# A change to a kernel

A Trainium2 kernel in raw Bass. Each change is traced through the code before it is run; then its result is given, and at the end why.

## The inputs

From the reference program:

~~~python
D_MODEL = 1024
BATCH = 1
SEQ = 512
DEPTH = 2
PLE_DIM = 256
A_HEADS = 8
A_HEAD_DIM = 64
IDX_HEADS = 4
IDX_DIM = 64
TOPK_MAX = 256
B_HEADS = 8
B_NOPE = 64
B_ROPE = 32
B_V = 64
Q_LORA = 384
KV_LORA = 256
C_CH = 512
CONV_W = 31
N_BRANCH = 3
BRANCH_W = 512
FF = (8 * D_MODEL + 3 * 256 - 1) // (3 * 256) * 256
ROPE_THETA = 10000.0
Q_BLOCK = 128
LN_EPS = 1e-5
RMS_EPS = 1e-6
ALPHA = (2 * DEPTH) ** 0.25
OUT_SCALE = (8 * DEPTH) ** -0.25
IN_SIZES = (A_HEADS * A_HEAD_DIM, A_HEAD_DIM, A_HEAD_DIM,
            IDX_HEADS * IDX_DIM, IDX_DIM, IDX_HEADS,
            Q_LORA, KV_LORA, B_ROPE,
            2 * C_CH,
            N_BRANCH * D_MODEL)
IN_SPLITS = tuple(int(v) for v in np.cumsum(IN_SIZES)[:-1])
N_IN = int(sum(IN_SIZES))
kernel_name = "hybrid_dsa_mla_conformer_deepnorm"
_drawn_inputs = setup_inputs
def setup_inputs(seed: int = 0) -> dict:
    key = jax.random.key(seed)
    ks = jax.random.split(key, 24)
    f32 = jnp.float32
    nrm = lambda k, shp, sc: jax.random.normal(k, shp, f32) * sc
    L, D = DEPTH, D_MODEL
    offset = jax.random.randint(ks[2], (BATCH, 1), 0, SEQ, dtype=jnp.int32)
    return {
        "x": nrm(ks[0], (BATCH, SEQ, D), 1.0),
        "p": nrm(ks[1], (DEPTH, BATCH, SEQ, PLE_DIM), 1.0),
        "positions": offset + jnp.arange(SEQ, dtype=jnp.int32)[None, :],
        "w_in": nrm(ks[3], (L, D, N_IN), D ** -0.5),
        "b_gate": nrm(ks[4], (L, N_BRANCH, D), 0.02),
        "q_norm_g": 1.0 + nrm(ks[5], (L, Q_LORA), 0.02),
        "w_uq": nrm(ks[6], (L, Q_LORA, B_HEADS * (B_NOPE + B_ROPE)), Q_LORA ** -0.5),
        "kv_norm_g": 1.0 + nrm(ks[7], (L, KV_LORA), 0.02),
        "w_ukv": nrm(ks[8], (L, KV_LORA, B_HEADS * (B_NOPE + B_V)), KV_LORA ** -0.5),
        "conv_w": nrm(ks[9], (L, CONV_W, C_CH), CONV_W ** -0.5),
        "conv_b": nrm(ks[10], (L, C_CH), 0.02),
        "conv_ln_g": 1.0 + nrm(ks[11], (L, C_CH), 0.02),
        "conv_ln_b": nrm(ks[12], (L, C_CH), 0.02),
        "w_branch": nrm(ks[13], (L, N_BRANCH, BRANCH_W, D), BRANCH_W ** -0.5 * OUT_SCALE),
        "w_out": nrm(ks[14], (L, D, D), D ** -0.5 * OUT_SCALE),
        "ln1_g": 1.0 + nrm(ks[15], (L, D), 0.02),
        "ln1_b": nrm(ks[16], (L, D), 0.02),
        "w_ffn_in": nrm(ks[17], (L, D, 2 * FF), D ** -0.5),
        "w_ffn_out": nrm(ks[18], (L, FF, D), FF ** -0.5 * OUT_SCALE),
        "w_ple_gate": nrm(ks[19], (L, D, D), D ** -0.5),
        "w_ple_proj": nrm(ks[20], (L, PLE_DIM, D), PLE_DIM ** -0.5 * OUT_SCALE),
        "ln2_g": 1.0 + nrm(ks[21], (L, D), 0.02),
        "ln2_b": nrm(ks[22], (L, D), 0.02),
    }
def setup_inputs(seed=0):
    import zlib
    import numpy as np
    out = dict(_drawn_inputs(seed))
    spreads = {}
    factors = {'b_gate': 8.0,
     'q_norm_g': 8.0,
     'w_uq': 3.286,
     'kv_norm_g': 8.0,
     'conv_b': 8.0,
     'conv_ln_g': 8.0,
     'conv_ln_b': 8.0}
    for name, (base, spread) in spreads.items():
        noise = np.random.default_rng([zlib.crc32(name.encode()), seed]).standard_normal(out[name].shape)
        drawn = base * np.exp(spread * noise) if base else spread * noise
        out[name] = __import__('jax').numpy.asarray(drawn.astype(out[name].dtype))
    for name, factor in factors.items():
        out[name] = (out[name] * factor).astype(out[name].dtype)
    return out
~~~

## The kernel

This version passes the check below. Parts that the changes do not touch are left out, as marked.

~~~python
from contextlib import ExitStack
import numpy as np
import concourse.bass as bass
from concourse import mybir
ALU = mybir.AluOpType
ACT = mybir.ActivationFunctionType
F32 = mybir.dt.float32
F32R = mybir.dt.float32r
I32 = mybir.dt.int32
P = 128
D = 1024
S = 512
L = 2
NT = S // P
DK = D // P
# ... lines 16 to 19 left out
BH, BN, BR, BV = 8, 64, 32, 64
BQ = BN + BR
# ... lines 22 to 25 left out
FK = FF // P
THETA = 10000.0
LN_EPS, RMS_EPS = 1e-5, 1e-6
ALPHA = float((2 * L) ** 0.25)
# ... lines 30 to 44 left out
TAKEN = -3e38
# ... lines 46 to 56 left out
T_PP = T_OUT + DK
T_R = T_PP + 4
NR, NG = 2, DK // 2
NS = NG + FK - NR
T_S = T_R + 2 * NR
T_FO = T_S + 2 * NS
PARTS = -(-FK // DK)
TILES = T_FO + PARTS * DK
# ... lines 65 to 78 left out
PAR, _at = {}, 0
for _n, _c in (("bg", 3 * DK), ("cw", CK * CW), ("gq", 3), ("gkv", 2), ("cb", CK), ("clg", CK), ("clb", CK),
               ("l1g", DK), ("l1b", DK), ("l2g", DK), ("l2b", DK)):
    PAR[_n] = _at
    _at += _c
NPAR = _at
HALVED = PAR["gq"]
UNITS = 2 * AH * NT
# ... lines 87 to 96 left out
SELECT_ROUNDS, SELECT_FRONT = TOPK // 8, 12
SELECT = [(k, part, qt) for k in range(SELECT_ROUNDS) for part in range(2) for qt in range(NT - 1, 0, -1)]
SELECT_LATE = SELECT[6 * SELECT_FRONT:]
# ... lines 100 to 115 left out
def attention_steps():
    parts = [(t, k) for t in range(GATES) for k in range(DK)]
    held = 4
    steps = [("rope", 0), ("prep", ("B", 0)), ("prep keys", ("B", 0))]
# ... lines 120 to 122 left out
    for slot in range(SLOTS):
# ... lines 124 to 139 left out
        if whole:
            steps.append(("value part", head))
# ... lines 142 to 157 left out
BANKED = list(BANK_AT)
# ... lines 159 to 163 left out
    return UNITS // 2 + 8 * (n - 2) + 7 if n >= 2 else 4 * (BH - 2 + n) + 3
def ready_at(unit):
    half = UNITS // 2
    return ("prep", ("B", unit // NT), "k") if unit < half else ("prep", ("A", (unit - half) // (2 * NT)), "")
HALF = S // 2
# ... lines 169 to 198 stand in the diff
        act.append((i - (6 if kind in ("a12", "a22") else 5) + 0.5, ("high", i)))
        if kind not in ("a11", "a12", "a22"):
            dve.append((i - 4 + 0.5, ("low", i)))
    for j in range(NS):
# ... lines 203 to 221 stand in the diff
def raw_count(t):
    if t < T_S + 4:
        return t // 2 + 1
    if t < T_FO:
        return T_S // 2 + (t - T_S) // 4 + 1
    return T_S // 2 + NS // 2 + (t - T_FO) // 2 + 1
RAWS = raw_count(TILES - 1)
# ... lines 229 to 231 left out
FRONT += [("scratch", n) for n in range(4, SCRATCH_T)] + [("tile", T_CONV + 1)]
for _q, _after in enumerate(([("tile", T_CONV + 2)], [("first half", T_CONV + 3)], [("tile", T_CONV + 3)])):
    FRONT += [("scratch", SCRATCH_T + IH * _q + _h) for _h in range(IH)] + _after
FRONT += [("tile", t) for t in range(T_U, T_GATE)]
CONV_PLACE = {}
# ... lines 237 to 243 stand in the diff
VS_FI = VS_LN1 + V_LN1
V_FI = NR + NG + 3 * (NS - NG)
VS_LN2 = VS_FI + V_FI
V_LAYER = VS_LN2 + V_LN2
class Steps:
    def __init__(self, engine, semaphore):
        self.engine, self.semaphore, self.base, self.n = engine, semaphore, 0, 0
    def stage(self, base):
        self.base, self.n = base, 0
    def done(self, instruction):
        instruction.then_inc(self.semaphore, 1)
        self.n += 1
    def wait(self, back=0):
# ... lines 257 to 259 left out
def build(nc, x_t, ple_t, pos, freq, weights, params, out):
    with ExitStack() as ctx:
# ... lines 262 to 276 left out
        par = sb("par", 82432, [P, NPAR])
        praw = sb("praw", 78336, [P, 2, S])
        small = sb("small", 83264, [P, 256])
# ... lines 280 to 331 left out
        th = sb("th", 78336, [P, 2, S])
        th_half, up_half = [[th[:, i, HALF * c:HALF * c + HALF] for c in range(2)] for i in range(2)]
        t_raw = sb("t_raw", A0 + 8192, [P, 4, KH, HALF])
        t_hi = sb("t_hi", A0 + 106496, [P, 4, KH, HALF], F32R)
        t_lo = sb("t_lo", A0 + 122880, [P, 4, KH, HALF], F32R)
        m1, m7, u2 = [sb(n, A0 + 139264 + 1024 * i, [P, HALF]) for i, n in enumerate(("m1", "m7", "u2"))]
# ... lines 338 to 343 left out
        psums = small[:, 0:8]
        rinv = small[:, 30:32]
        nmax = small[:, 60:64]
        ssq = small[:, 8:16]
        rms = small[:, 16:24]
        eps_ln = small[:, 24:25]
# ... lines 350 to 356 stand in the diff
        key_rope = small[:, 128:256].rearrange("p (t r) -> p t r", t=NT)
        psum = ctx.enter_context(nc.psum_tensor("banks", [P, 8, 512], F32))
        raw_loaded = [sem("raw_loaded0"), sem("raw_loaded1")]
        hi_ready, lo_ready, tile_used = sem("hi_ready"), sem("lo_ready"), sem("tile_used")
# ... lines 361 to 395 left out
        z_ready, x_high, x_ready, z_full = (
            sem("z_ready"), sem("x_high"), sem("x_ready"), sem("z_full"))
# ... lines 398 to 403 left out
        x_raw = sem("x_raw")
        r_low = sem("r_low")
        t_made, t_high, t_low = sem("t_made"), sem("t_high"), sem("t_low")
        unit_high, unit_low, unit_used = sem("unit_high"), sem("unit_low"), sem("unit_used")
        a11_low = sem("a11_low")
        sum1, sum3, sum2, sum4 = sem("sum1"), sem("sum3"), sem("sum2"), sem("sum4")
# ... lines 410 to 424 left out
        def column(name, j):
            return par[:, PAR[name] + j:PAR[name] + j + 1]
        def raw_tile(j, c):
            return wraw2[c][:] if j % 2 else wraw[:, c, :]
        def raw_unit(kind, j):
            if kind in ("a12", "a21"):
                return raw_tile(j, 0)[:, 0:HT] if kind == "a21" else raw_tile(j, 0)[:, HT:TILE]
            if kind in ("a11", "a22"):
                return raw_tile(j, 1)[:, 0:HT] if kind == "a11" else raw_tile(j, 1)[:, HT:TILE]
            if kind == "s3":
                return ring(wl_raw, UNIT_AT[("s3", j)])
            return psum[:, {"s1": S1_BANK, "s2": S2_BANK, "s4": S4_BANK}[kind], :]
# ... lines 437 to 443 left out
        def _(sp):
            for t in range(2):
                sp.dma_start(wraw[:, t, :], weights[t]).then_inc(raw_loaded[t], 16)
                for j in range(2 * t, DK if t else 2):
                    sp.dma_start(u[:, j], x_t[:, j]).then_inc(x_loaded[j], 16)
            sp.wait_ge(first_low, 1)
            def load(t, tile):
                sp.wait_ge(lo_ready, tile - 1)
# ... lines 452 to 459 stand in the diff
            for layer in range(L):
                first = layer * TILES
                with sp.Fori(first // 2 + (layer == 0), (first + T_S) // 2 + 1) as m:
                    for t in range(2):
                        load(t, m * 2 + t)
                for j in range(1, NS + 1):
                    for c in range(2):
                        load_block(j, c, layer, first + T_S + 2 * j + c)
                with sp.Fori((first + T_S) // 2 + NS + 1, (first + TILES) // 2) as m:
                    for t in range(2):
                        load(t, m * 2 + t)
            for k, j in enumerate(OUT_ORDER):
                sp.wait_ge(z_full, k + 1)
                sp.dma_start(out[:, j], u[:, j]).then_inc(out_stored, 16)
            sp.wait_ge(out_stored, 16 * DK)
        @block.gpsimd
        def _(pool):
# ... lines 477 to 480 left out
            nc.gpsimd.memset(small[:, 64:72], 0.0).then_inc(consts_ready, 1)
            nc.gpsimd.memset(small[:, 76:128], 0.0).then_inc(consts_ready, 1)
# ... lines 483 to 487 left out
            def low(t, first):
                pool.wait_ge(hi_ready, first + (t + 1))
                nc.gpsimd.tensor_tensor(wl[:, t % WS, :], wraw[:, t % 2, :], wh[:, t % WS, :].bitcast(F32),
                                        ALU.subtract).then_inc(lo_ready, 1)
            pool.wait_ge(hi_ready, 1)
            nc.gpsimd.tensor_tensor(wl[:, 0, FIRST:TILE], wraw[:, 0, FIRST:TILE], wh[:, 0, FIRST:TILE].bitcast(F32),
                                    ALU.subtract).then_inc(lo_ready, 1)
# ... lines 495 to 500 left out
            def tap(layer, k):
                product, acc, h, w = yb[:, 2], yb[:, 3], hconv[:, 0, k:k + S], column("cw", k)
                at = layer * (POOL_TAPS - 1) + k
                if k == 0:
                    pool.wait_ge(conv_in, layer * CK + 1)
                    nc.gpsimd.tensor_scalar(acc, h, w, column("cb", 0), ALU.mult, ALU.add).then_inc(tapped, 1)
                    return
                pool.wait_ge(tapped, layer * POOL_TAPS + k)
                nc.gpsimd.tensor_scalar(product, h, w, None, ALU.mult).then_inc(product_ready, 1)
                pool.wait_ge(product_ready, at)
                nc.gpsimd.tensor_tensor(acc, acc, product, ALU.add).then_inc(tapped, 1)
# ... lines 512 to 590 left out
        def _(act):
# ... lines 592 to 598 left out
            def high(t, first):
# ... lines 600 to 602 left out
            def gate(t, first, bank, dst, bias, done):
                act.wait_ge(tile_used, first + (t + 1 + START))
                nc.scalar.activation(dst, psum[:, bank, :], ACT.Tanh, scale=0.5, bias=bias).then_inc(done, 1)
            def attention(layer, first):
                units, turns = layer * UNITS, layer * TURNS
                def arrived(kind, n, part=""):
                    act.wait_ge(turned, turns + (TURN_AT[(kind, n, part)] + 1))
# ... lines 610 to 633 left out
                def exponentials(n):
                    w = width(n % NT)
                    act.wait_ge(masked, units + (n + 1))
                    nc.scalar.activation(pbuf[:, n % 3, 0:w], pbuf[:, n % 3, 0:w], ACT.Exp, scale=-1.0,
                                         bias=nmax[:, n % 4:n % 4 + 1],
# ... lines 639 to 700 left out
            def deviation(layer, n):
                act.wait_ge(warmed, layer * 2 + (n + 1 + START))
                nc.scalar.activation(warm, eps_ln, ACT.Sqrt).then_inc(warmed, 1)
                act.wait_ge(var_ready, layer * 2 + (n + 1))
                nc.scalar.activation(var4, var4, ACT.Sqrt, bias=eps_ln).then_inc(sd_ready, 1)
            def norm_high(layer, n, j):
# ... lines 707 to 712 stand in the diff
            act.wait_ge(raw_loaded[0], 16)
            nc.scalar.activation(wh[:, 0, 0:FIRST], wraw[:, 0, 0:FIRST], ACT.Copy).then_inc(first_high, 1)
            input_high(0)
            nc.scalar.activation(wh[:, 0, FIRST:TILE], wraw[:, 0, FIRST:TILE], ACT.Copy).then_inc(hi_ready, 1)
            input_high(1)
            high(1, 0)
            for j in range(2, 6):
                input_high(j)
            high(2, 0)
# ... lines 722 to 724 left out
            for layer in range(L):
                first = layer * TILES
                for kind, n in FRONT:
                    if kind == "first half":
                        continue
                    if kind == "tile":
                        if layer == 0 or n > 0:
                            high(n + LEAD, first)
                        if n == 1:
# ... lines 734 to 737 left out
                            act.wait_ge(x_ready, layer * 16 + DK)
                            act.dma_start(par[:], params[layer]).then_inc(
# ... lines 740 to 772 left out
                    else:
# ... lines 774 to 778 left out
                        elif n < SCRATCH_T:
                            if n == 4:
                                act.wait_ge(par_loaded, layer * 16 + 16)
                            nc.scalar.activation(ch[:, n - 4], psum[:, bank, :], ACT.Copy,
                                                 scale=column("gq", n - 4)).then_inc(scratch_act, 1)
# ... lines 784 to 805 left out
                for q in range(12):
                    high(T_BR + q + LEAD, first)
                    if q == 1:
                        act.wait_ge(stat_ready, layer * 2 + 2)
                        nc.scalar.activation(rstd_c[:], psum[:, 1, :], ACT.Sqrt, scale=float(D // CC),
                                             bias=eps_ln).then_inc(sd_c, 1)
# ... lines 812 to 830 left out
                for k in range(DK):
                    high(T_OUT + k + LEAD, first)
                    for j in {0: (4, 5), 2: (6, 7)}.get(k, ()):
# ... lines 834 to 838 left out
                high(T_PP + LEAD, first)
# ... lines 840 to 843 left out
                                             scale=0.5).then_inc(pp_out, 1)
                for j in range(DK):
                    norm_high(layer, 0, j)
                    if j % 2 == 0:
# ... lines 848 to 853 stand in the diff
                    if what == "high":
                        kind, j = FFN_UNITS[n]
                        if n < RING:
                            act.wait_ge(tile_used, first + (T_R + n // 2 + 1 + START))
                        else:
                            act.wait_ge(unit_used, used + (n - RING))
                        if kind in ("a11", "a12", "a22"):
                            c = 0 if kind == "a12" else 1
                            if j % 2:
                                act.wait_ge(raw2_loaded[c], 16 * (layer * NS // 2 + (j + 1) // 2))
                            else:
                                act.wait_ge(raw_loaded[c], 16 * (layer * RAWS + raw_count(T_S + 2 * j + c)))
                        else:
                            act.wait_ge({"s1": sum1, "s2": sum2, "s3": sum3, "s4": sum4}[kind], at + (j + 1))
                            if kind == "s2" and j == 0:
                                act.wait_ge(sum4, at + 1)
                        nc.scalar.activation(ring(wh, n), raw_unit(kind, j), ACT.Copy).then_inc(unit_high, 1)
                    elif what == "tile":
                        act.wait_ge(unit_used, used + (NU - RING + 2 * n + 1))
                        if n == 0:
# ... lines 874 to 886 stand in the diff
                        act.wait_ge(ffn_s, layer * NR + (n + 1))
                        nc.scalar.activation(hh[:, n, :], th[:, n, :], ACT.Copy, scale=0.5).then_inc(ffn_high, 1)
                    elif what == "m1":
                        act.wait_ge(unit_used, used + UNIT_AT[("a11", n)])
                        if at + n > 0:
                            act.wait_ge(c11_ready, at + n)
                        nc.scalar.activation(m1[:], psum[:, A_BANK[n % 2], 0:HALF], ACT.Copy).then_inc(m1_copied, 1)
                    elif what == "m7":
                        act.wait_ge(unit_used, used + UNIT_AT[("s3", n)])
                        if at + n > 0:
                            act.wait_ge(c22_ready, at + n)
                        nc.scalar.activation(m7[:], psum[:, E_BANK, 0:HALF], ACT.Copy).then_inc(m7_copied, 1)
                    elif what == "u2":
                        act.wait_ge(unit_used, used + UNIT_AT[("s2", n)])
                        if at + n > 0:
                            act.wait_ge(c21_ready, at + n)
                        nc.scalar.activation(u2[:], psum[:, A_BANK[n % 2], 0:HALF], ACT.Copy).then_inc(u2_copied, 1)
                    elif what == "th first" and n < NG:
# ... lines 905 to 908 left out
                    elif what == "th second" and n < NG:
                        act.wait_ge(c22_ready, at + (n + 1))
                        act.wait_ge(unit_used, used + UNIT_AT[("s4", n)])
                        nc.scalar.activation(psum[:, A_BANK[n % 2], :], psum[:, A_BANK[n % 2], :], ACT.Tanh,
                                             scale=0.5).then_inc(th_second, 1)
                    elif what == "th first":
# ... lines 915 to 919 left out
                    elif what == "high first":
                        act.wait_ge(product_first, at + (n + 1))
                        if n == NS - 2:
                            act.wait_ge(lo_ready, first + (T_S + 2 * NS - 1))
                            act.wait_ge(sum4, layer * NS + NS)
                        nc.scalar.activation(hh[:, n - NG + NR, 0:HALF], psum[:, G_BANK, 0:HALF], ACT.Copy,
                                             scale=-0.5).then_inc(high_first, 1)
                    elif what == "th second":
                        act.wait_ge(unit_used, used + UNIT_AT[("s4", n)])
# ... lines 929 to 953 left out
                else:
# ... lines 955 to 958 left out
                    for j in OUT_ORDER:
                        if j in POOL_OUT:
                            act.wait_ge(scaled_out, POOL_OUT.index(j) + 1)
                            ins = nc.scalar.activation(u[:, j], u[:, j], ACT.Identity, scale=column("l2g", j),
                                                       bias=column("l2b", j))
                        else:
                            act.wait_ge(z_ready, layer * 16 + (DK + j + 1))
                            ins = nc.scalar.activation(u[:, j], u[:, j], ACT.Identity, bias=column("l2b", j))
                        ins.then_inc(z_full, 1)
        @block.tensor
        def _(pe):
# ... lines 970 to 973 left out
            def arrived(t, first):
                pe.wait_ge(lo_ready, first + (t + 1))
# ... lines 976 to 990 left out
            def group(t, layer, first):
# ... lines 992 to 1005 left out
                src_h, src_l, k0 = (xh, xl, 0) if g < 4 else (ch, cl, 0 if name == "uq" else 3)
# ... lines 1007 to 1050 left out
            def attention(layer, first):
                units, turns = layer * UNITS, layer * TURNS
                def bank_for(kind, n, part=""):
                    at = BANKED.index((kind, n, part))
                    if at >= 3:
                        before = BANKED[at - 3]
# ... lines 1057 to 1096 left out
                def value(hd):
# ... lines 1098 to 1106 left out
                    high, low = pt_h[hd % 2], pt_l
# ... lines 1108 to 1198 left out
            for layer in range(L):
# ... lines 1200 to 1265 left out
                def x_block(kk):
                    pe.wait_ge(x_ready, layer * 16 + (DK + kk + 1))
                side_by_side(T_R, R_BANKS[0][0], xh, xl, x_block)
                pe.wait_ge(pp_out, layer * DK + DK)
                for c in range(2):
                    if c == 1:
                        pe.wait_ge(r_low, layer + 1)
                    project(T_R + 2 + c, first, xh, xl, DK, [R_BANKS[1][c]], waits=c == 0)
                def unit(i):
                    kind, j = FFN_UNITS[i]
# ... lines 1276 to 1288 stand in the diff
                        pe.wait_ge(h_done, layer * FK + (NR + j - 2 - NG + 1))
                    elif kind == "a11" and j >= 2:
                        pe.wait_ge(gated, layer * NG + (j - 1))
                    elif kind == "s3":
                        if j == 0:
# ... lines 1294 to 1296 left out
                    elif kind == "s4":
                        pe.wait_ge(c22_ready, at + 1)
                    elif kind == "s2":
                        pe.wait_ge(m1_copied, at + 1)
                    elif kind == "a12":
# ... lines 1302 to 1305 left out
                    elif kind == "a22":
                        pe.wait_ge(m7_copied, at + 1)
                    elif kind == "s1":
                        pe.wait_ge(u2_copied, at + 1)
                    bank = {"a12": B_BANK, "s3": E_BANK, "a22": E_BANK}.get(kind, A_BANK[j % 2])
                    onto = kind not in ("a11", "a12", "s3")
                    for k in range(KH):
                        if source == "x":
                            tok_h, tok_l = xh[:, k0 + k, token:token + HALF], xl[:, k0 + k, token:token + HALF]
# ... lines 1315 to 1322 left out
                pe.sem_inc(tile_used, 2 * NS)
                for j in range(DK):
                    pe.wait_ge(u_ready, layer * 16 + (DK + j + 1))
                    if j < 2:
                        pe.wait_ge((c21_ready, c11_ready)[j], layer * NS + NS)
# ... lines 1328 to 1336 left out
        def _(dve):
# ... lines 1338 to 1356 left out
            v.tensor_tensor(wl[:, 0, 0:FIRST], wraw[:, 0, 0:FIRST], wh[:, 0, 0:FIRST].bitcast(F32),
                            ALU.subtract).then_inc(first_low, 1)
# ... lines 1359 to 1396 left out
            def select(step, back):
# ... lines 1398 to 1405 left out
                else:
                    ins = v.match_replace(work[:, span], best, src, TAKEN)
# ... lines 1408 to 1411 left out
            def attention(layer, last_conv_input):
                units, turns = layer * UNITS, layer * TURNS
                acc = psum[:, 5, :]
                def mask(n):
                    qt = n % NT
                    w = width(qt)
                    bias = causal[:, S - w:S] if n < UNITS // 2 or qt == 0 else keep_bias[:, wide(qt):wide(qt) + w]
# ... lines 1419 to 1464 left out
                def lows(kind, which):
                    if kind == "rope":
                        bank = BANK_AT[("rope", 0, "")]
                        dve.wait_ge(turn_out, turns + (TURN_AT[("rope", 0, "")] + 1))
                        for b in range(2):
                            ins = v.tensor_tensor(k_l[BN:BQ, b, :], psum[BN:BQ, bank, :],
# ... lines 1471 to 1497 left out
                for slot in range(UNITS + NORM_LAG):
# ... lines 1499 to 1504 left out
                    late = SELECT_LATE[k:k + 2] if k >= 0 else []
# ... lines 1506 to 1522 left out
            def norm(layer, n, start, tile):
# ... lines 1524 to 1551 left out
                for j in range(DK):
                    ins = v.scalar_tensor_tensor(u[:, j], psum[:, 0, :], -4.0, u[:, j], ALU.mult, ALU.add)
                    if j < 4:
                        ins.then_inc(shifted, 1)
# ... lines 1556 to 1584 left out
                v.tensor_tensor(var4, by_square[:, 0:NT], scale4, ALU.subtract).then_inc(var_ready, 1)
# ... lines 1586 to 1600 left out
                for j in range(DK + 1):
                    if j < mine:
# ... lines 1603 to 1606 left out
                        v.scalar_tensor_tensor(u[:, j], u[:, j], column(g, j), scale, ALU.mult,
                                               ALU.mult).then_inc(z_ready, 1)
# ... lines 1609 to 1611 left out
                    if 0 <= i < DK and not last:
                        dve.wait_ge(x_high, x0 + (DK + i + 1))
                        v.scalar_tensor_tensor(xl[:, i], u[:, i], column(b, i), xh[:, i].bitcast(F32), ALU.add,
                                               ALU.subtract).then_inc(x_ready, 1)
            dve.sem_inc(passed, 1)
            for layer in range(L):
                first = layer * TILES
# ... lines 1619 to 1626 stand in the diff
                         h_idx[:, :, 192 * k:192 * k + 192].rearrange("p t (h d) -> p t h d", h=3), roped_idx,
                         layer * 2 + (k + 1))
                steps.done(v.tensor_scalar(wi_half, h_idx[:, :, G_WI:G_WI + IH], IH ** -0.5, None, ALU.mult))
                steps.done(v.memset(hconv[:, :, 0:CW - 1], 0.0))
                dve.wait_ge(group_out, layer * OUTS + 8)
# ... lines 1632 to 1650 left out
                def c_lows(n):
                    dve.wait_ge(scratch_act, layer * SCRATCH + (n + 1))
                    v.scalar_tensor_tensor(cl[:, n - 4], psum[:, n % 4, :], column("gq", n - 4),
                                           ch[:, n - 4].bitcast(F32), ALU.mult, ALU.subtract).then_inc(c_low, 1)
# ... lines 1655 to 1704 left out
                for c in range(4):
                    dve.wait_ge(y_high, layer * 12 + (5 + c))
                    v.tensor_tensor(yl[0][:, c], ya[:, c], yh[0][:, c].bitcast(F32), ALU.subtract).then_inc(y_low, 1)
                def branch(q):
# ... lines 1709 to 1725 left out
                    if br == 2:
                        for c in range(2):
                            n = 2 * pair + c
                            dve.wait_ge(merged_high, layer * DK + (n + 1))
                            v.scalar_tensor_tensor(ml[:, n], gb[:, n], 0.5, mh[:, n].bitcast(F32), ALU.mult,
                                                   ALU.subtract).then_inc(merged_low, 1)
# ... lines 1732 to 1736 left out
                def swish(j):
# ... lines 1738 to 1741 left out
                    if j >= 1:
                        dve.wait_ge(y_high, layer * 12 + (8 + j))
                        v.scalar_tensor_tensor(yl[2][:, j - 1], conv(j - 1), 0.5,
                                               yh[2][:, j - 1].bitcast(F32), ALU.mult, ALU.subtract).then_inc(y_low, 1)
# ... lines 1746 to 1757 left out
                steps.end("V_CONV", V_CONV)
                dve.wait_ge(p_high, layer + 1)
                v.tensor_tensor(pl[:], praw[:], ph[:].bitcast(F32), ALU.subtract).then_inc(p_low, 1)
                steps.stage(layer * V_LAYER + VS_LN1)
                def residual(j):
                    if j < DK:
                        dve.wait_ge(scaled, layer * DK + (j + 1))
                        v.scalar_tensor_tensor(u[:, j], xl[:, j].bitcast(F32), ALPHA, psum[:, 4 + j % 4, :], ALU.mult,
                                               ALU.add).then_inc(residual_ready, 1)
# ... lines 1767 to 1775 stand in the diff
                    used = layer * NU + 1
                    if what == "low":
                        kind, j = FFN_UNITS[n]
                        dve.wait_ge(unit_high, layer * NU + (n + 1))
                        v.tensor_tensor(ring(wl, n), raw_unit(kind, j), ring(wh, n).bitcast(F32),
                                        ALU.subtract).then_inc(unit_low, 1)
                    elif what == "tile low":
# ... lines 1783 to 1807 stand in the diff
                            ins = v.scalar_tensor_tensor(t_lo[:, n], t_raw[:, n], -1.0, t_hi[:, n].bitcast(F32),
                                                         ALU.mult, ALU.subtract)
                        ins.then_inc(t_low, 1)
                    elif what == "hidden":
                        tc = th[:, n, :]
# ... lines 1813 to 1815 left out
                        dve.wait_ge(tile_used, first + (T_R + 2 * n + 2 + START))
                        v.tensor_tensor(tc, tc, psum[:, R_BANKS[n][1], :], ALU.mult).then_inc(ffn_s, 1)
                    elif what == "hidden low":
                        dve.wait_ge(ffn_high, layer * NR + (n + 1))
                        v.scalar_tensor_tensor(hl[:, n, :], th[:, n, :], 0.5, hh[:, n, :].bitcast(F32), ALU.mult,
                                               ALU.subtract).then_inc(h_done, 1)
                    elif what == "sum3":
                        i, j = UNIT_AT[("s3", n)], n
                        for c in range(2):
                            if j % 2:
                                dve.wait_ge(raw2_loaded[c], 16 * (layer * NS // 2 + (j + 1) // 2))
                            else:
                                dve.wait_ge(raw_loaded[c], 16 * (layer * RAWS + raw_count(T_S + 2 * j + c)))
                        if i < RING:
                            dve.wait_ge(tile_used, first + (T_R + i // 2 + 1 + START))
                        else:
                            dve.wait_ge(unit_used, used + (i - RING))
                        v.tensor_tensor(raw_unit("s3", j), raw_unit("a11", j), raw_unit("a21", j),
                                        ALU.add).then_inc(sum3, 1)
                    elif what == "sum1":
                        if n >= 1:
                            dve.wait_ge(unit_low, layer * NLOW + (LOW_UNIT_AT[("s1", n - 1)] + 1))
                        v.tensor_tensor(raw_unit("s1", n), raw_unit("a22", n), raw_unit("a21", n),
                                        ALU.add).then_inc(sum1, 1)
                    elif what == "sum2":
                        dve.wait_ge(sum1, at + (n + 1))
                        if n >= 1:
                            dve.wait_ge(unit_low, layer * NLOW + (LOW_UNIT_AT[("s2", n - 1)] + 1))
                            dve.wait_ge(sum4, at + n)
                        v.tensor_tensor(raw_unit("s2", n), raw_unit("s1", n), raw_unit("a11", n),
                                        ALU.add).then_inc(sum2, 1)
                    elif what == "sum4":
                        dve.wait_ge(sum2, at + (n + 1))
                        if n >= 1:
                            dve.wait_ge(unit_low, layer * NLOW + (LOW_UNIT_AT[("s4", n - 1)] + 1))
                        v.tensor_tensor(raw_unit("s4", n), raw_unit("s2", n), raw_unit("a12", n),
                                        ALU.add).then_inc(sum4, 1)
                    elif what == "c11":
                        dve.wait_ge(unit_used, used + UNIT_AT[("a12", n)])
# ... lines 1855 to 1860 left out
                    elif what == "c21":
                        dve.wait_ge(unit_used, used + UNIT_AT[("a22", n)])
                        dve.wait_ge(u2_copied, at + (n + 1))
                        if n < NG:
                            v.scalar_tensor_tensor(psum[:, G_BANK, HALF:S], psum[:, E_BANK, 0:HALF], -1.0, u2[:],
                                                   ALU.mult, ALU.subtract).then_inc(c21_ready, 1)
# ... lines 1867 to 1870 left out
                        v.tensor_tensor(up_half[0], psum[:, E_BANK, 0:HALF], u2[:], ALU.add).then_inc(c21_ready, 1)
                    elif what == "c22":
                        dve.wait_ge(unit_used, used + UNIT_AT[("s1", n)])
# ... lines 1874 to 1887 left out
                    elif what in ("low first", "low second") and n < NG:
# ... lines 1889 to 1893 left out
                        ins = v.scalar_tensor_tensor(x, x, ALPHA, g, ALU.mult, ALU.add)
# ... lines 1895 to 1962 left out
        (a11, a12), (a21, a22) = [np.split(block, 2, axis=2) for block in pair]
# ... lines 1964 to 1970 left out
_OUT = (P, DK, S)
def kernel(x, p, positions, w_in, b_gate, q_norm_g, w_uq, kv_norm_g, w_ukv, conv_w, conv_b, conv_ln_g, conv_ln_b,
# ... lines 1973 to 2000 left out
    args = [nc.dram_tensor(n, a.shape, mybir.dt.from_np(a.dtype), kind="ExternalInput").ap()
            for n, a in arrays.items()]
    args.append(nc.dram_tensor("out", _OUT, F32, kind="ExternalOutput").ap())
    x_t, ple_t, pos, freq_t, weights, par, out = args
# ... lines 2005 to 2007 left out
~~~

## The check

Each version is built for the chip and then run in the instruction-level simulator with its race detector on. The run must end, and the outputs must be finite and agree with the reference within bounds. A version can fail by a data race, a semaphore race, a deadlock, NaN or inf, wrong values, a read of memory that it has not written, or a refusal by the build. The simulator fills memory that was never written with NaN and refuses most reads of bytes that still belong to an earlier tile.

## Change 1, to the kernel above

~~~diff
--- before.py
+++ after.py
@@ -169,30 +169,31 @@
 HT = TILE // 2
 RING = 2 * WS
 KH = DK // 2
-FFN_UNITS = []
-for _j in range(NS):
-    FFN_UNITS += [("a11", _j), ("s3", _j)] + ([("s4", _j - 1)] if _j else [])
-    FFN_UNITS += [("s2", _j), ("a12", _j), ("a22", _j), ("s1", _j)]
+FFN_UNITS = [("a11", 0), ("a12", 0), ("a11", 1), ("a12", 1), ("s3", 0), ("s2", 0), ("a22", 0), ("s1", 0), ("s3", 1),
+             ("s4", 0), ("s2", 1), ("a22", 1), ("s1", 1)]
+for _j in range(2, NS):
+    FFN_UNITS += [("a11", _j), ("s3", _j), ("s4", _j - 1), ("s2", _j), ("a12", _j), ("a22", _j), ("s1", _j)]
 FFN_UNITS.append(("s4", NS - 1))
 UNIT_AT = {u: i for i, u in enumerate(FFN_UNITS)}
 NU = len(FFN_UNITS)
 LOW_UNITS = [u for u in FFN_UNITS if u[0] not in ("a11", "a12", "a22")]
 LOW_UNIT_AT = {u: i for i, u in enumerate(LOW_UNITS)}
 NLOW = len(LOW_UNITS)
+TILE_UNIT_AT = {u: i for i, u in enumerate(u for u in FFN_UNITS if u[0] in ("a12", "a22"))}
 PRODUCT = {"a11": ("x", 0, 0), "a12": ("x", KH, 0), "s4": ("x", KH, HALF), "s1": ("t", 0, 0), "s3": ("t", 1, 0),
            "s2": ("t", 2, 0), "a22": ("t", 3, 0)}
 A_BANK, E_BANK, B_BANK, G_BANK, S1_BANK, S2_BANK, S4_BANK = (0, 1), 2, 3, 4, 5, 6, 7
 R_BANKS = ((2, 3), (1, 4))
 T3, T2, T4, T1 = 1, 2, 3, 0
-T_MADE = {T3: 4, T2: 8, T4: 12, T1: 13}
-T_ORDER = (T3, T2, T4, T1)
+T_MADE = {T1: 1, T3: 2, T2: 3, T4: 4}
+T_HIGHS, T_LOWS = (T1, T3, T2, T4), (T3, T2, T1, T4)
 def ffn_steps():
-    act = [(-9, ("t high", T3)), (-8.9, ("t high", T2)), (-8.8, ("gate", 0)), (-4.4, ("gate", 1)), (-1.4, ("t high", T4)),
-           (1.2, ("t high", T1)), (10, ("hidden high", 0)), (17, ("hidden high", 1))]
-    act += [(1.6 + 0.6 * j, ("bias", j)) for j in range(DK)]
-    dve = [(-9, ("t", T3)), (-8.95, ("t", T2)), (-8.9, ("tile low", T_R + 3)), (-8.8, ("t low", T3)),
-           (-8.7, ("t low", T2)), (-8.6, ("hidden", 0)), (-6, ("sum3", 0)), (-4.6, ("sum1", 0)), (-3.9, ("sum4", 0)),
-           (-1.4, ("t", T4)), (-0.3, ("t", T1)), (-0.2, ("t low", T4)), (-0.1, ("t low", T1)), (1.55, ("hidden", 1)),
+    act = [(-9.1, ("t high", T1)), (-9, ("t high", T3)), (-8.9, ("t high", T2)), (-8.8, ("gate", 0)), (-4.4, ("gate", 1)),
+           (2.4, ("t high", T4)), (10, ("hidden high", 0)), (17, ("hidden high", 1))]
+    dve = [(-9.1, ("t", T1)), (-9, ("t", T3)), (-8.95, ("t", T2)), (-8.9, ("tile low", T_R + 3)), (-8.8, ("t low", T3)),
+           (-8.7, ("t low", T2)), (-8.6, ("hidden", 0)), (-6, ("sum3", 0)), (-4.6, ("sum1", 0)), (-4, ("sum2", 0)),
+           (-3.9, ("sum4", 0)), (0.3, ("hidden", 1)), (1.6, ("t", T4)), (2.1, ("t low", T1)), (3.2, ("t low", T4)),
+           (3.55, ("sum3", 1)), (3.6, ("sum1", 1)), (5.6, ("sum2", 1)), (10.5, ("c11", 1)),
            (11, ("hidden low", 0)), (18, ("hidden low", 1))]
     pool = []
     for i, (kind, j) in enumerate(FFN_UNITS):
@@ -203,19 +204,21 @@
         at = {kind: UNIT_AT[(kind, j)] for kind in PRODUCT}
         late = 1 if j < NG else 0
         act += [(at["a11"] + 1, ("m1", j)), (at["s3"] + 1, ("m7", j)), (at["s2"] + 1, ("u2", j)),
-                (at["a12"] + 2 + late, ("th first", j)), (at["s4"] + 1, ("th second", j))]
+                (at["a22"] + 2 if j < NG else at["a12"] + 2, ("th first", j)), (at["s4"] + 1, ("th second", j))]
         if j >= NG:
             act += [(at["a22"] + 3, ("high first", j)), (at["s4"] + 3, ("high second", j))]
-        dve += [(at["a12"] + 1, ("c11", j)), (at["a22"] + 1, ("c21", j)), (at["s1"] + 1, ("c22", j)),
+        if j != 1:
+            dve.append((at["a12"] + 1, ("c11", j)))
+        dve += [(at["a22"] + 1, ("c21", j)), (at["s1"] + 1, ("c22", j)),
                 (at["a22"] + 2 + late, ("product first", j)), (at["a22"] + 4, ("low first", j)),
-                (at["s4"] + 2, ("product second", j)), (at["s4"] + (3 if late else 4), ("low second", j)),
-                (at["s2"] - 6, ("sum2", j))]
+                (at["s4"] + 2, ("product second", j)), (at["s4"] + (3 if late else 4), ("low second", j))]
         if j:
-            dve.append((at["a11"] - 1 + 0.6, ("sum4", j)))
+            dve.append((at["s4"] - 9.4, ("sum4", j)))
+        if j >= 2:
+            dve.append((at["s2"] - 6, ("sum2", j)))
         pool += [(at[kind] - 5, ("low", at[kind])) for kind in ("a11", "a12", "a22")]
-        if j < NS - 1:
-            at = UNIT_AT[("a11", j + 1)]
-            dve += [(at - 6 if j else 1.56, ("sum3", j + 1)), (at - 4.4, ("sum1", j + 1))]
+        if j >= 2:
+            dve += [(at["a11"] - 6, ("sum3", j)), (at["a11"] - 4.4, ("sum1", j))]
     act += [(NU - 6 + 0.6, ("tile", 0)), (NU - 4 + 0.6, ("tile", 1)), (NU - 2 + 0.6, ("tile", 2))]
     return [sorted(steps, key=lambda step: step[0]) for steps in (act, dve, pool)]
 FFN_ACT, FFN_DVE, FFN_POOL = ffn_steps()
@@ -237,7 +240,7 @@
 for _j in range(CK):
     for _v in range(2):
         CONV_PLACE[(T_CONV if _j < 2 else T_U + 2) + 2 * _j + _v] = (_j, _v)
-V_FRONT, V_ATTN, V_CONV, V_LN1, V_LN2 = 128 - len(SELECT_LATE), 109 + len(SELECT_LATE), 5, 22, 22
+V_FRONT, V_ATTN, V_CONV, V_LN1, V_LN2 = 127 - len(SELECT_LATE), 109 + len(SELECT_LATE), 5, 22, 22
 VS_ATTN = V_FRONT
 VS_CONV = VS_ATTN + V_ATTN
 VS_LN1 = VS_CONV + V_CONV
@@ -350,7 +353,6 @@
         warm = small[:, 25:26]
         mean4, var4, scale4 = small[:, 48:52], small[:, 52:56], small[:, 56:60]
         posf = small[:, 26:30]
-        bias_step = small[:, 26:30]
         wi_half = small[:, 32:48].rearrange("p (t h) -> p t h", t=NT)
         top8 = sb("top8", A0 + 17920, [P, 24])
         posi = small[:, 72:76].bitcast(I32)
@@ -452,8 +454,11 @@
                 sp.dma_start(wraw[:, t, :], weights[bass.ds(tile, 1)].rearrange("a p n -> (a p) n")).then_inc(
                     raw_loaded[t], 16)
             def load_block(j, c, layer, tile):
-                sp.wait_ge(lo_ready, tile - 3)
-                if j >= 2:
+                if j < 2:
+                    sp.wait_ge(lo_ready, tile - 3)
+                else:
+                    before = TILE_UNIT_AT[(("a12", "a22")[c], j - 2)]
+                    sp.wait_ge(lo_ready, layer * TILES + (T_S + before + 1))
                     sp.wait_ge(sum4, layer * NS + (j - 1))
                 loaded = (raw_loaded, raw2_loaded)[j % 2][c]
                 sp.dma_start(raw_tile(j, c), weights[bass.ds(tile, 1)].rearrange("a p n -> (a p) n")).then_inc(loaded, 16)
@@ -707,6 +712,9 @@
                 act.wait_ge(z_ready, layer * 16 + (8 * n + j + 1))
                 nc.scalar.activation(xh[:, j], u[:, j], ACT.Identity,
                                      bias=column(("l1b", "l2b")[n], j)).then_inc(x_high, 1)
+            def biased(layer, j):
+                act.wait_ge(x_ready, layer * 16 + (DK + j + 1))
+                nc.scalar.activation(u[:, j], u[:, j], ACT.Identity, bias=column("l1b", j)).then_inc(x_raw, 1)
             def input_high(j):
                 act.wait_ge(x_loaded[j], 16)
                 nc.scalar.activation(xh[:, j], u[:, j], ACT.Copy).then_inc(x_high, 1)
@@ -848,6 +856,10 @@
                         embedding_out(j // 2)
                         if j < 6:
                             high(T_PP + j // 2 + 1 + LEAD, first)
+                    if j >= 2:
+                        biased(layer, j - 2)
+                biased(layer, DK - 2)
+                biased(layer, DK - 1)
                 def ffn(what, n):
                     at = layer * NS
                     used = layer * NU + 1
@@ -874,13 +886,9 @@
                             act.sem_inc(hi_ready, 2 * NS)
                         high_tile(T_FO + n)
                     elif what == "t high":
-                        act.wait_ge(t_made, layer * T_MADE[T1] + T_MADE[n])
+                        act.wait_ge(t_made, layer * T_MADE[T4] + T_MADE[n])
                         nc.scalar.activation(t_hi[:, n], t_raw[:, n], ACT.Copy,
                                              scale=-1.0 if n in (T2, T4) else 1.0).then_inc(t_high, 1)
-                    elif what == "bias":
-                        act.wait_ge(x_ready, layer * 16 + (DK + n + 1))
-                        act.wait_ge(t_made, layer * T_MADE[T1] + T_MADE[T1])
-                        nc.scalar.activation(u[:, n], u[:, n], ACT.Identity, bias=column("l1b", n)).then_inc(x_raw, 1)
                     elif what == "gate":
                         gate(T_R + 2 * n, first, R_BANKS[n][0], th[:, n, :], 0.0, ffn_th)
                     elif what == "hidden high":
@@ -1276,13 +1284,13 @@
                     at = layer * NS + j
                     source, k0, token = PRODUCT[kind]
                     if kind in ("a12", "a22"):
-                        arrived(T_S + 2 * j + (kind == "a22"), first)
+                        arrived(T_S + TILE_UNIT_AT[(kind, j)], first)
                     elif kind == "a11":
                         pe.wait_ge(a11_low, at + 1)
                     else:
                         pe.wait_ge(unit_low, layer * NLOW + (LOW_UNIT_AT[(kind, j)] + 1))
                     if j == 0 and source == "t":
-                        pe.wait_ge(t_low, layer * 4 + (T_ORDER.index(k0) + 1))
+                        pe.wait_ge(t_low, layer * 4 + (T_LOWS.index(k0) + 1))
                     if kind == "a11" and j == 1:
                         pe.wait_ge(ffn_s, layer * NR + NR)
                     elif kind == "a11" and j >= NG + 2:
@@ -1619,8 +1627,6 @@
                 steps.stage(layer * V_LAYER)
                 dve.wait_ge(par_loaded, layer * 16 + 16)
                 steps.done(v.tensor_scalar(par[:, 0:HALVED], par[:, 0:HALVED], 0.5, None, ALU.mult))
-                b0 = PAR["l1b"]
-                steps.done(v.tensor_tensor(bias_step, par[:, b0 + KH:b0 + DK], par[:, b0:b0 + KH], ALU.subtract))
                 dve.wait_ge(group_out, layer * OUTS + 4)
                 for k in range(2):
                     rope(h_idx[:, :, 192 * k:192 * k + 192].rearrange("p t (h d) -> p t h d", h=3), 3, AD // 2, 0,
@@ -1767,9 +1773,8 @@
                 norm(layer, 0, residual, lambda j: T_OUT + j)
                 steps.end("V_LN1", V_LN1)
                 steps.stage(layer * V_LAYER + VS_FI)
-                first_half, last_half = slice(0, HALF), slice(HALF, S)
-                made = layer * T_MADE[T1]
-                dve.wait_ge(z_ready, layer * 16 + DK)
+                b11, b12, b21, b22 = [u[:, k:k + KH, c:c + HALF] for k in (0, KH) for c in (0, HALF)]
+                made = layer * T_MADE[T4]
                 dve.wait_ge(pp_out, layer * DK + DK)
                 def ffn(what, n):
                     at = layer * NS
@@ -1783,25 +1788,18 @@
                         dve.wait_ge(hi_ready, first + (n + 1))
                         v.tensor_tensor(wl[:, n % WS, :], wraw[:, n % 2, :], wh[:, n % WS, :].bitcast(F32),
                                         ALU.subtract).then_inc(r_low, 1)
-                    elif what == "t" and n == T3:
-                        for k in range(KH):
-                            v.scalar_tensor_tensor(t_raw[:, T3, k], u[:, KH + k, last_half], bias_step[:, k:k + 1],
-                                                   u[:, k, last_half], ALU.add, ALU.subtract).then_inc(t_made, 1)
-                    elif what == "t" and n == T2:
-                        dve.wait_ge(t_made, made + T_MADE[T3])
-                        for k in range(KH):
-                            v.scalar_tensor_tensor(t_raw[:, T2, k], u[:, k, first_half], column("l1b", k),
-                                                   t_raw[:, T3, k], ALU.add, ALU.add).then_inc(t_made, 1)
-                    elif what == "t" and n == T4:
-                        dve.wait_ge(t_made, made + T_MADE[T2])
-                        for k in range(KH):
-                            v.scalar_tensor_tensor(t_raw[:, T4, k], u[:, KH + k, first_half], column("l1b", KH + k),
-                                                   t_raw[:, T2, k], ALU.add, ALU.subtract).then_inc(t_made, 1)
-                    elif what == "t" and n == T1:
-                        v.tensor_tensor(t_raw[:, T1], u[:, 0:KH, first_half], u[:, 0:KH, last_half],
-                                        ALU.subtract).then_inc(t_made, 1)
+                    elif what == "t":
+                        dve.wait_ge(x_raw, layer * DK + (KH if n == T1 else DK))
+                        if n in (T2, T4):
+                            dve.wait_ge(t_made, made + T_MADE[T3 if n == T2 else T2])
+                        minuend, subtrahend = {T1: (b11, b12), T3: (b22, b12), T4: (b21, t_raw[:, T2])}.get(n, (b11, None))
+                        if n == T2:
+                            ins = v.tensor_tensor(t_raw[:, T2], b11, t_raw[:, T3], ALU.add)
+                        else:
+                            ins = v.tensor_tensor(t_raw[:, n], minuend, subtrahend, ALU.subtract)
+                        ins.then_inc(t_made, 1)
                     elif what == "t low":
-                        dve.wait_ge(t_high, layer * 4 + (T_ORDER.index(n) + 1))
+                        dve.wait_ge(t_high, layer * 4 + (T_HIGHS.index(n) + 1))
                         if n in (T1, T3):
                             ins = v.tensor_tensor(t_lo[:, n], t_raw[:, n], t_hi[:, n].bitcast(F32), ALU.subtract)
                         else:
~~~

### Trace

1. Hunks in order.
 - Module level: `FFN_UNITS` is reordered for j=0 and j=1. `TILE_UNIT_AT` is added. `T_MADE` and the T orders are changed, and so are the start times of the ACT and DVE step lists. `c11`, `th first`, `sum4`, `sum2`, `sum3` and `sum1` get new times.
 - `V_FRONT` drops from 128 to 127.
 - `bias_step` (small 26:30) is removed.
 - `load_block`: new `lo_ready` counts for `wraw`/`wraw2`.
 - ACT: `biased` is added (reads `u`, `x_ready`; writes `u`, `x_raw`) and called in the LN1 loop. The `bias` step is removed and the `t high` wait changed.
 - PE: `arrived` index for a12/a22, and `t_low` index through `T_LOWS`.
 - DVE: the `bias_step` instruction is removed, the `z_ready` wait is dropped, and the T sums are rewritten.

2. Unit indices. The first list gives a11_0=0, a12_0=1, a11_1=2, a12_1=3, s3_0=4, s2_0=5, a22_0=6, s1_0=7, s3_1=8, s4_0=9, s2_1=10, a22_1=11, s1_1=12. Each j from 2 then starts at A=13+7(j-2): a11=A, s3=A+1, s4_{j-1}=A+2, s2=A+3, a12=A+4, a22=A+5, s1=A+6. FF=2816, so FK=22, NG=4, NR=2 and NS=24. For j=23, A=160: s3_23=161, s4_22=162, s2_23=163, a12=164, a22=165, s1=166, and the appended s4_23=167. NU=168.

3. Do the T sums still compute the same matrices? b11, b12, b21 and b22 are the biased quarters of `u`. T3 = b22-b12, T2 = b11+T3, T4 = b21-T2 and T1 = b11-b12. The old T3 used `bias_step` = l1b[KH+k]-l1b[k], which is the same value. All operands are [P,4,256] fp32 in SBUF. This closes.

4. T counts. DVE makes T1, T3, T2, T4, giving `t_made` 1, 2, 3, 4, as in `T_MADE`. T2 waits for made+2 and T4 for made+3. ACT copies in `T_HIGHS` order T1, T3, T2, T4 (times -9.1, -9, -8.9, 2.4). DVE lows run T3 (-8.8), T2 (-8.7), T1 (2.1), T4 (3.2), as in `T_LOWS`. T low for T1 waits for t_high 1, already passed. s3_0 needs t_low 1, s2_0 needs 2, s1_0 needs 3 under T1 index 0, and a22_0 is T4, needing 4. a22_0 at unit 6 precedes s1_0 in PE order, and both lows stand at times 2.1 and 3.2. No count is short.

5. Does `biased` race with readers of raw `u`? It waits `x_ready, layer*16 + (DK + j + 1)`, which DVE raises on finishing `xl[:, j]`, the last normalisation read of `u[:, j]`. The ACT read into `xh` precedes it on a strict FIFO engine, and `x_ready` itself depends on `x_high`. T1 waits for x_raw KH and the other sums for DK, which covers the dropped `z_ready` wait. Call j-2 follows `norm_high(j)`, so it does not ask for an x_ready that lacks its x_high. This closes.

6. `V_FRONT` is one less for one removed `steps.done`, and stage bases derive from it. The two agree.

7. `load_block`. j=2, c=0 waits for lo_ready first+T_S+1 (a12_0); c=1 waits for first+T_S+3 (a22_0, the third tile unit). j=3 waits for +2 and +4. j=24 uses key 22, which exists. The a21 and a11 reads by the sums are covered by `sum4` ≥ layer*NS+(j-1). Pool lows follow unit order, so PE's `arrived(T_S + TILE_UNIT_AT...)` matches. This closes on the printed lines.

8. DVE order of the sums at the start. sum3_0 -6, sum1_0 -4.6, sum2_0 -4, sum4_0 -3.9, sum3_1 3.55, sum1_1 3.6, sum2_1 5.6. sum4_1 has time 15-9.4, also 5.6. Could the tie put sum4_1 first, with its wait on `sum2, at + (n + 1)` unmet? The two floats are equal, the sort is stable, and sum2_1 is in the list literal ahead of the append. It stays first. sum4_1 also needs the low of s4_0 (unit 9), at 9-3.5 = 5.5, already issued.

9. Middle trip, j=2: s4_2 is 22, so sum4_2 is at 12.6. Its wait is on the low of s4_1 (unit 15), at 11.5. sum2_2 is at 10, earlier. In general s4_j = A+9, sum4 is at A-0.4 and the low of s4_{j-1} at A+2-3.5 = A-1.5, so the low is always ahead.

10. Last trip, j=23. Here s4_23 does not follow another a11 and s3; it is appended at 167 = A+7, not A+9. The new line `dve.append((at["s4"] - 9.4, ("sum4", j)))` gives 157.6. The low of s4_22 is placed by `dve.append((i - 4 + 0.5, ("low", i)))` with i=162: 158.5. So sum4_23 comes before low 162 on DVE. The removed formula, a11-1+0.6, gave 159.6, after the low.

11. Is the wait really on that low? For sum4 with n=23: `dve.wait_ge(unit_low, layer * NLOW + (LOW_UNIT_AT[("s4", n - 1)] + 1))`. Low units before index 13: s3_0, s2_0, s1_0, s3_1, s4_0, s2_1, s1_1, which is 7. Blocks j=2 to 22 add 84, giving 91. s3_23 has low index 91 and s4_22 has 92, so layer 0 waits for unit_low ≥ 93. Lows issued by DVE before 157.6 end with s3_23 (unit 161, time 157.5), so the value is 92. The 93rd increment is the `.then_inc(unit_low, 1)` of DVE's own `low` step, behind the blocked wait in the same queue. The printed code has no other `unit_low` producer.

12. Could anything else free it? PE needs unit_low 93 for s4_22 too, and neither ACT nor Pool raises `unit_low`. The loop that issues `FFN_DVE` is left out, but the list is sorted by time and no printed line reorders it.

13. Remaining places. a12_1 at unit 3 reuses B_BANK before c11_1, but its wait is in the left-out lines 1302 to 1305; c11_0, at time 2, does not depend on later units. The new `th first` time a22+2 delays that step for j=0, from 6 to 8, and leaves j=1 to 3 at their old times. G_BANK guards for c11_1 (10.5, after `low first` 0 at 10) are partly left out. No finding there.

14. Ranking. The self-wait at sum4_23 in layer 0 is certain on every schedule. The forecast is a hang: DVE stops at count 92 waiting for 93, before any output is stored.

Verdict before the run: it deadlocks (chance of passing: 4 in 100).

### Result

The version failed with a data race.

~~~text
PsumBankConflict: PSUM bank conflict (core 0): DVE READ(banks) and the earlier Activation READ(banks) both use PSUM bank 6, partitions 0-31, and nothing orders them: the earlier instruction is Activation instruction #524 and engine DVE is only synchronized with Activation instructions through #522.
Prior Instruction I-2583 : ACT Activation wait:S[sum2]>=2 out=[dt.float32r@sb_wh_52_set+1024:[[4096, 128], [1, 512]]] in=[dt.float32@banks_set+3072:[[4096, 128], [1, 512]], 0, 1, 0] func=ActivationFunctionType.Copy  update:S[unit_high]++1
Current Instruction I-19399 : DVE TensorTensor wait:S[unit_low]>=5 out=[dt.float32@banks_set+3584:[[4096, 128], [1, 512]]] in=[dt.float32@banks_set+3072:[[4096, 128], [1, 512]], dt.float32@sb_wraw2a_124_set+512:[[1024, 128], [1, 512]]] op=AluOpType.add  update:S[sum4]++1
~~~

## Trying a fix

The message names `sum4` of j=1: DVE waits `unit_low` >= 5, reads bank 6 and writes bank 7. The unordered ACT instruction, waiting `sum2` >= 2, is the high of s2_1, also reading bank 6. In `FFN_DVE`, `at["s4"] - 9.4` gives 15 - 9.4 = 5.6, before the s2_1 low at 10 - 4 + 0.5 = 6.5. That low's `unit_high` wait is what orders `sum4` after ACT's read; count 5 only covers s4_0. The same line puts sum4_23 at 157.6, before lows 158.5 and 159.5, the deadlock of steps 10 and 11. A repair must place `sum4` after its s2 low. Keying it to s2 gives 6.6 and 159.6 and leaves j=2 to 22 at A - 0.4; an added ACT wait would leave the last trip blocked.

~~~diff
--- before.py
+++ after.py
@@ -214,5 +214,5 @@
                 (at["s4"] + 2, ("product second", j)), (at["s4"] + (3 if late else 4), ("low second", j))]
         if j:
-            dve.append((at["s4"] - 9.4, ("sum4", j)))
+            dve.append((at["s2"] - 3.4, ("sum4", j)))
         if j >= 2:
             dve.append((at["s2"] - 6, ("sum2", j)))
~~~

Each `sum4` from j=1 on now follows the low of its own s2, whose `unit_high` wait covers ACT's read of bank 6, and the low of the previous s4, which it counts. Moving sum4_1 from 5.6 to 6.6 delays only block 3's load, the high of s4_1 at 10.5 and `sum2` of j=2 at 10, so no cycle appears. No count or space changes. The remaining risk is a second fault in the reordered first two trips, where several bank guards are left out. Chance of passing: 82 in 100.

The patched version passed the check.

The pass confirms that the patched version has neither the bank 6 conflict nor the hang of steps 10 and 11; it was not run on a chip. The patch cures both with one line. It gives up only the earlier place of `sum4` 1, which now stands behind the low of unit 10; the new unit order stays. No run tested the j=23 placement alone. The try's "must place `sum4` after its s2 low" is stricter than the rule: a DVE wait on `unit_high` for s2_1 in front of `sum4` 1 would order the two reads as well, and against the hang the last trip needs only that `sum4` stands after the low of the previous s4; its own two reads of bank 6 must be ordered too.

## Why change 1 failed

The deciding rule is in the message and in the Trainium skill's PSUM page: ScalarE and VectorE reads of one bank × quadrant at once collide, with status 1004 and wrong data. A chip whose two reads overlap would be harmed; not run on one.

Before the change a11_1 was unit 6 and s2_1 unit 9, so `sum4` 1 stood at 5.6, behind low 9 at 5.5. For j=0 the guard is ACT's own: `if kind == "s2" and j == 0:` is followed by a wait on `sum4`.

The trace in hindsight. Step 8 went wrong. It placed `sum2` 1 and `sum4` 1 at the same time, then tested the tie only for the `sum2` wait and the low of s4_0. It assumed that met data dependencies sufficed and did not ask which other engine reads bank 6. The printed `high` step for unit 10, waiting on `sum2`, and DVE's wait on `unit_high` in the low at 6.5 would have shown that the ordering wait now came after `sum4` 1. The special j=0 wait on `sum4` marks the same hazard. Step 9 likewise compared `sum4` with the s4 low and with `sum2`, but not with the low of s2_j at A-0.5, whose wait orders ACT's read.

Steps 10 and 11 recount correctly. No run showed that hang, as the race was reported first, in j=1 of layer 0; the hang also rests on the left-out loop issuing `FFN_DVE` in list order. The patched version lacks it: `at["s2"] - 3.4` gives 159.6. Step 14 ranked this late fault first, so the verdict named a deadlock and missed the reported race.

To carry over. When a change re-times steps in a per-engine order list, recheck for each moved PSUM read or write which other engine reads or writes the same bank and quadrant, and whether a wait on either engine still orders the two, at the special first trips as well as the last.
